# A change to a kernel

A Trainium2 kernel in Tile for eight cores. Each change is traced through the code before it is run; then its result is given, and at the end why.

## The inputs

From the reference program:

~~~python
D_MODEL = 1024
BATCH = 1
SEQ = 256
DEPTH = 2
CTX_LEN = 256
GRID_W = 64
ATTN_WIDTH = D_MODEL // 2
RWKV_WIDTH = D_MODEL - ATTN_WIDTH
ATTN_QK_DIM = 64
ATTN_V_DIM = 2 * ATTN_QK_DIM
ATTN_HEADS = ATTN_WIDTH // ATTN_V_DIM
ROPE_THETA = 10000.0
Q_BLOCK = 128
SUBLN_EPS = 1e-5
RWKV_HEAD = 64
RWKV_HEADS = RWKV_WIDTH // RWKV_HEAD
DECAY_LORA = 32
AAA_LORA = 32
MV_LORA = 32
GATE_LORA = 96
LNX_EPS = 64e-5
IN_SIZES = (ATTN_WIDTH, ATTN_WIDTH, ATTN_WIDTH,
            RWKV_WIDTH, RWKV_WIDTH, RWKV_WIDTH,
            2 * DECAY_LORA, 2 * AAA_LORA, GATE_LORA)
N_IN = sum(IN_SIZES)
D_FF = 2816
N_EXPERTS = 8
TOP_K = 2
D_FF_EXPERT = 3584
NORM_EPS = 1e-6
kernel_name = "hybrid_diffattn_rwkv7_moe_dit"
~~~

The reference program's inputs, by name, type and shape, before any split over the cores:

~~~text
x: bfloat16 [1, 256, 1024]
c: bfloat16 [1, 1024]
ctx: bfloat16 [1, 256, 1024]
c_ctx: bfloat16 [1024]
ada_w: bfloat16 [2, 1024, 6144]
ada_b: bfloat16 [2, 6144]
norm1_g: bfloat16 [2, 1024]
norm2_g: bfloat16 [2, 1024]
w_in: bfloat16 [2, 1024, 3296]
w_out: bfloat16 [2, 1024, 1024]
diff_lambda: bfloat16 [2, 4, 64]
subln_g: bfloat16 [2, 128]
rwkv_mu: bfloat16 [2, 3, 2, 512]
rwkv_w0: bfloat16 [2, 2, 512]
rwkv_w2: bfloat16 [2, 2, 32, 512]
rwkv_a0: bfloat16 [2, 2, 512]
rwkv_a2: bfloat16 [2, 2, 32, 512]
rwkv_v0: bfloat16 [1, 512]
rwkv_v1: bfloat16 [1, 512, 32]
rwkv_v2: bfloat16 [1, 32, 512]
rwkv_g2: bfloat16 [2, 96, 512]
rwkv_k_k: bfloat16 [2, 512]
rwkv_k_a: bfloat16 [2, 512]
rwkv_r_k: bfloat16 [2, 512]
lnx_w: bfloat16 [2, 512]
lnx_b: bfloat16 [2, 512]
ffn_w1: bfloat16 [1, 1024, 2816]
ffn_w3: bfloat16 [1, 1024, 2816]
ffn_w2: bfloat16 [1, 2816, 1024]
router_w: bfloat16 [1, 1024, 8]
exp_w1: bfloat16 [1, 8, 1024, 3584]
exp_w3: bfloat16 [1, 8, 1024, 3584]
exp_w2: bfloat16 [1, 8, 3584, 1024]
final_g: bfloat16 [1024]
~~~

## The kernel

This version passes the check below. Parts that the changes do not touch are left out, as marked.

~~~python
import contextlib
import math
import ml_dtypes
import numpy as np
import concourse.bass as bass
from concourse import mybir
BF = mybir.dt.bfloat16
HF = mybir.dt.float16
F32 = mybir.dt.float32
F32R = mybir.dt.float32r
I32 = mybir.dt.int32
A = mybir.AluOpType
F = mybir.ActivationFunctionType
AX = mybir.AxisListType
CAPS = (96, 112, 128, 144, 160, 176, 208, 256)
GROUPS = [list(range(8))]
KAPPA = -math.exp(-0.5)
HEADS8 = ("core_a", "core_b", "hbm")
def input_shard_spec():
    s = HEADS8
    return {
        "rwkv_w0": (None, None, s),
# ... lines 23 to 40 left out
def _tables():
    p = np.arange(128)
    P, Q = np.meshgrid(p, p, indexing="ij")
    chunk = (P // 64) == (Q // 64)
    blk = (P // 16) == (Q // 16)
    lt, le, gt, ge = P < Q, P <= Q, P > Q, P >= Q
    mfull = np.stack([np.stack([lt & chunk, le & chunk]), np.stack([gt & chunk, ge & chunk])])
    m16t = np.stack([lt & blk, gt & blk])
    m16 = np.stack([gt & blk, lt & blk])
    ml = np.stack([gt & chunk & ~blk, lt & chunk & ~blk])
    ident = np.eye(128)
    cen = np.concatenate([ident, ident - ((P // 64) == (Q // 64)) / 64.0], axis=1)
    rot = np.zeros((128, 128))
    for b in range(0, 128, 32):
        for j in range(16):
            rot[b + j + 16, b + j] = -1.0
            rot[b + j, b + j + 16] = 1.0
    tri = (P < Q).astype(float)
    iota = np.broadcast_to(np.arange(256), (128, 256))
    cols = [
        mfull.transpose(2, 0, 1, 3).reshape(128, 512),
        m16t.transpose(1, 0, 2).reshape(128, 256),
        m16.transpose(1, 0, 2).reshape(128, 256),
        ml.transpose(1, 0, 2).reshape(128, 256),
        rot,
        tri,
        iota,
        cen,
    ]
    bft = np.concatenate([c.astype(np.float32) for c in cols], axis=1)
    inv = 10000.0 ** (-np.arange(0, 32, 2, dtype=np.float32) / 32)
    t = np.arange(256)
    row, col = (t // 64).astype(np.float32), (t % 64).astype(np.float32)
    dims = np.arange(64)
    ang = np.where((dims < 32)[:, None], row[None, :], col[None, :]) * inv[dims % 16][:, None]
    cos, sin = np.cos(ang), np.sin(ang)
    f32t = np.concatenate([np.tile(cos, (2, 1)), np.tile(sin, (2, 1))], axis=1)
    return bft.astype(ml_dtypes.bfloat16), f32t.astype(np.float32), ident.astype(ml_dtypes.bfloat16)
def kernel(tc, ins, outs):
    Kernel(tc, ins, outs).run()
class Kernel:
    def __init__(self, tc, ins, outs):
        self.tc, self.nc, self.ins, self.out = tc, tc.nc, ins, outs[0]
        self.n = 0
        self.stack = contextlib.ExitStack()
        self.tanhs, self.lnset, self.lnlast = [], None, None
    def T(self, pool, shape, dt, tag, bufs=None):
        self.n += 1
        key = (getattr(pool, "name", id(pool)), tag)
        kw = {} if bufs is None else {"bufs": bufs}
        return pool.tile(list(shape), dt, name=f"{tag}_{self.n}", tag=tag, **kw)
    def PS(self, tag, shape=(128, 512), dt=F32, bufs=None):
        bufs = {"n0": 3, "n1": 3}.get(tag, bufs)
        return self.T(self.psum, shape, dt, tag, bufs)
    def exchange(self, pairs, **kw):
        tc = self.tc
        with tc.collective(replica_groups=GROUPS, shared_outs=[o for o, _ in pairs], sems=len(pairs)) as cc:
            incs = [cc.remote_dma_broadcast_einops(o, i, remote_sem=s, **kw) for s, (o, i) in zip(cc.sems, pairs)]
            for s, inc, (o, _) in zip(cc.sems, incs, pairs):
                cc.wait_inc(s, inc, acquire=[o])
    def gather(self, *pairs):
        self.exchange(pairs, repeat="R p f -> S p R f")
    def a2a(self, *pairs):
        self.exchange(pairs, rearrange="R P S F -> S P R F")
    def warm(self, n, after, tag="pj"):
        ps = self.PS(tag)
        for j in range(n):
            i = self.nc.tensor.matmul(ps[:], lhsT=self.onesb[:], rhs=self.mfull, start=j == 0, stop=j == n - 1)
            if j == 0:
                self.nosync(i, *after)
    def nosync(self, later, *earlier):
        for e in earlier:
            if e is not None:
                self.after(later, e, sync=False)
    def logexp(self):
        i = self.nc.scalar.preload_act_table_set("natural_log_exp_and_others")
        self.nosync(i, *self.tanhs)
        self.tanhs = []
        self.lnset = i
    def tanh(self, out, in_, **kw):
        i = self.nc.scalar.activation(out=out, in_=in_, func=F.Tanh, **kw)
        self.tanhs.append(i)
        if self.lnlast is not None:
            self.nosync(i, self.lnlast)
        return i
    def rsqrt(self, out, in_, scale, eps):
        bias = 0.0 if eps is None else self.eps[eps][: out.shape[0], :]
        i = self.nc.scalar.activation(out=out, in_=in_, func=F.Ln, scale=scale, bias=bias)
        self.nosync(i, self.lnset)
        self.lnlast = self.nc.scalar.activation(out=out, in_=out, func=F.Exp, scale=-0.5)
    def run(self):
        tc = self.tc
        with tc.sbuf_pool(name="per", bufs=1) as per:
            self.per = per
            pscm = tc.psum_pool(name="ps", bufs=2)
            self.psum = pscm.__enter__()
            with tc.sbuf_pool(name="ffn", bufs=1) as self.ffnp:
                with tc.sbuf_pool(name="l0", bufs=1) as self.wp:
                    adap = tc.sbuf_pool(name="adap", bufs=1, side="right")
                    self.adap = adap.__enter__()
                    with tc.sbuf_pool(name="emb", bufs=1) as self.emb:
                        self.setup()
                    def between():
                        self.own_tokens()
                        yield
                        yield from self.setup2()
                        adap.__exit__(None, None, None)
                        self.wl1 = self.enter(tc.sbuf_pool(name="wl1", bufs=1, side="right"))
                        self.layer1_tiles()
                    with tc.sbuf_pool(name="o0", bufs=1) as op:
                        with tc.sbuf_pool(name="m0", bufs=1) as pool:
                            self.mixer(0, pool, op, between)
                        self.mixer_out(0, op)
                self.ewp = self.enter(tc.sbuf_pool(name="ewp", bufs=1, side="right"))
                self.layer0()
            with tc.sbuf_pool(name="o1", bufs=1) as op:
                with tc.sbuf_pool(name="m1", bufs=1, reuse_waits="tile") as pool:
                    H1 = self.norm_gather(pool, 1, 0, 64, "h1")
                    self.h = lambda k, s: H1[k // 4][:, :, k % 4, 32 * s : 32 * s + 32]
                    self.hall = lambda k: H1[k // 4][:, :, k % 4, :].rearrange("p r (s t) -> p s r t", s=2)
                    self.mixer(1, pool, op)
                with tc.sbuf_pool(name="moe", bufs=1, reuse_waits="tile") as self.mp:
                    self.moe_buffers()
                    self.mixer_out(1, op)
                    H3 = self.norm_gather(self.mp, 1, 1, 32, "h3")
                    pscm.__exit__(None, None, None)
                    with tc.psum_pool(name="mps", bufs=1, reuse_waits="tile") as self.psum:
                        self.moe(H3)
                    with tc.psum_pool(name="fps", bufs=1, reuse_waits="tile") as self.psum:
                        self.combine()
            self.stack.close()
    def enter(self, cm):
        return self.stack.enter_context(cm)
    def load(self, out, in_, after=None):
        i = self.nc.sync.dma_start(out=out, in_=in_)
        if after is not None:
            self.after(i, after)
        return i
    def after(self, later, earlier, sync=True):
        cls = mybir.DependencyClass.Sync if sync else mybir.DependencyClass.NoSync
        info = mybir.DependencyInfo(cls, mybir.DependencyReason.DATA)
        self.tc.add_manual_dep(later.ins, earlier.ins.name, info, reason="paced load")
    def setup(self):
        nc, ins, per, wp = self.nc, self.ins, self.per, self.wp
        T = self.T
# ... lines 186 to 188 left out
        self.half = half
        g, sd = nc.gpsimd.dma_start, nc.scalar.dma_start
        bft, f32t, ident = _tables()
        bfd, f32d, idd = (nc.inline_tensor(x, name=n) for x, n in ((bft, "bft"), (f32t, "f32t"), (ident, "idt")))
# ... lines 193 to 220 left out
        v = nc.vector
        onesb = T(per, [128, 128], BF, "onesb")
        onesr = T(per, [128, 128], F32R, "onesr")
        idf = T(per, [128, 128], F32, "idf")
# ... lines 225 to 230 left out
        for e in (1e-6, 1e-5, 64e-5):
            t = T(per, [128, 1], F32, f"eps{len(self.eps)}")
            v.memset(t[:], e)
            self.eps[e] = t
        v.memset(onesb[:], 1.0)
        v.tensor_copy(out=onesr[:], in_=onesb[:])
        v.tensor_copy(out=idh[:], in_=idt[:])
        v.tensor_copy(out=idf[:], in_=idt[:])
        for d in range(2):
            v.tensor_copy(out=id2[64 * d : 64 * d + 64, :], in_=idt[64 * d : 64 * d + 64, 64 * d : 64 * d + 64])
        self.onesr, self.onesb, self.idf, self.idh, self.id2 = onesr, onesb, idf[:], idh, id2[:]
        pc = T(per, [128, 166], F32, "pc")
        pa = self.PS("n0", (128, 32), BF)
        nc.tensor.transpose(pa[:], raA[:], self.idb[0:32, 0:32])
        v.tensor_copy(out=pc[:, 0:32], in_=pa[:])
# ... lines 246 to 250 left out
        self.tanh(th[:], pc[:, 0:16].rearrange("p (s k) -> p s k", s=2), scale=0.5)
        self.logexp()
        v.tensor_scalar(out=th[:], in0=th[:], scalar1=0.5, scalar2=0.5, op0=A.mult, op1=A.add)
        for s in range(2):
# ... lines 255 to 258 left out
        M = T(per, [128, 2, 6, 8, 2], F32, "M")
# ... lines 260 to 263 left out
        self.gather((rc1[:], pay1[:]))
        pa = self.PS("n1", (128, 96), BF)
        nc.tensor.transpose(pa[:], rab[:], self.idb[0:96, 0:96])
        v.tensor_copy(out=pc[:, 70:166], in_=pa[:])
# ... lines 268 to 283 left out
        self.load(cf[:], f32d[:], first)
        self.mfull = cb[:, 0:512]
        self.m16t, self.m16, self.ml = cb[:, 512:768], cb[:, 768:1024], cb[:, 1024:1280]
        self.rotm, self.trim, self.iota = cb[:, 1280:1408], cb[:, 1408:1536], cb[:, 1536:1792]
# ... lines 288 to 310 left out
        self.win, self.wo, self.ffn = [w0], [wo0], (f1, f3, f2)
        pa = self.PS("n0", (128, 38), BF)
        nc.tensor.transpose(pa[:], raB[:], self.idb[0:38, 0:38])
        pb = self.PS("n1", (64, 64), BF)
        nc.tensor.transpose(pb[:, 0:19], rb[0:19, :], self.idb[0:19, 0:19])
        v.tensor_copy(out=pc[:, 32:70], in_=pa[:])
# ... lines 317 to 339 left out
    def diags(self, l, pool):
        nc, T, der, ph = self.nc, self.T, self.der, self.ph
        for j in (1, 2, 0):
            t = T(pool, [128, 3, 128], HF, f"mixd{l}{j}")
            c = 6 * l + 2 * j
            for i, co in enumerate((der[:, 3 * l + j : 3 * l + j + 1], ph[:, c : c + 1], ph[:, c + 1 : c + 2])):
                x = (nc.gpsimd if l else nc.vector).tensor_scalar(out=t[:, i, :], in0=self.idh[:], scalar1=co, scalar2=None, op0=A.mult)
                if l:
                    self.nosync(x, self.bhlast)
            self.mixd[l, j] = t
    def setup2(self):
        nc, ins, per, wp, T = self.nc, self.ins, self.per, self.wp, self.T
# ... lines 352 to 354 left out
        li = [0.8 - 0.6 * math.exp(-0.3 * l) for l in range(2)]
        nc.gpsimd.dma_start(out=dl[:].rearrange("p l a b n -> p (l a b n)"), in_=ins["diff_lambda"].rearrange("l a n -> (l a n)").unsqueeze(0).to_broadcast([128, 512]))
        dm = T(self.adap, [128, 2, 2, 64], F32, "dm")
        nc.gpsimd.tensor_tensor(out=dm[:].rearrange("p l a n -> p (l a) n"), in0=dl[:, :, :, 0, :].rearrange("p l a n -> p (l a) n"), in1=dl[:, :, :, 1, :].rearrange("p l a n -> p (l a) n"), op=A.mult)
        ls = T(self.adap, [128, 4], F32, "ls")
        red = v.tensor_reduce(out=ls[:], in_=dm[:].rearrange("p l a n -> p (l a) n"), axis=AX.X, op=A.add)
        self.after(red, self.hlast, sync=False)
        nc.scalar.activation(out=ls[:], in_=ls[:], func=F.Exp)
        nlam = T(per, [128, 2], F32, "nlam")
# ... lines 364 to 383 left out
        for j, co in enumerate((c0v[:], mv[:, 0, :], mv[:, 1, :])):
            nc.gpsimd.tensor_tensor(out=dv[:, :, 32 * j : 32 * j + 32], in0=v1[:], in1=co.unsqueeze(2).to_broadcast([128, 4, 32]), op=A.mult)
        wvt = T(self.adap, [128, 4, 128], BF, "wvt")
        tp = self.PS("pj", (128, 512), BF)
# ... lines 388 to 410 left out
        em = T(self.per, [128, 8, 96], HF, "em")
        nc.gpsimd.tensor_copy(out=em[:], in_=rc2[:, :, 20:68].bitcast(HF))
        self.em = em
        self.coef(0, 1)
        self.coef(1, 0)
        self.coef(1, 1)
    def layer1_tiles(self):
        self.win.append(self.T(self.wl1, [128, 8, 800], BF, "win1"))
        self.wo.append(self.T(self.wl1, [128, 8, 1024], BF, "wo1"))
    def load_layer1(self, gate):
        self.load_win(self.wl1, 1, gate, gate, self.win[1])[1]()
    def load_wout1(self, gate):
        self.load(self.wo[1][:], self.ins["w_out"][1].rearrange("(k p) n -> p k n", p=128), gate)
    def expert_prefetch(self):
        self.ew = [self.ins[f"exp_w{i}"][0, 0] for i in (1, 3, 2)]
        self.wt = [self.T(self.ewp, [128, 4096], BF, f"ew{j}") for j in range(8)]
    def chunk_loads(self, lo, hi, gate):
        for j in range(lo, hi):
            self.chunk_load(j, j, gate)
    def moe_buffers(self):
        self.wt += [self.T(self.mp, [128, 4096], BF, f"ew{j}") for j in range(8, 12)]
    def chunk(self, j, slot):
        w = self.wt[slot][:]
        return w.rearrange("p (k n) -> p k n", k=4 if j % 3 == 2 else 8)
    def chunk_load(self, j, slot, gate=None):
        f, w = divmod(j, 3)
        src = self.ew[w]
        src = src[f * 512 : f * 512 + 512, :] if w == 2 else src[:, f * 512 : f * 512 + 512]
        self.load(self.chunk(j, slot), src.rearrange("(k p) n -> p k n", p=128), gate)
    def coef(self, l, which):
        nc = self.nc
        M, g = self.M, (self.g1, self.g2)[which]
        a = self.T(self.per, [128, 8, 2], F32, f"coef{l}{which}")
        nc.vector.tensor_scalar(out=a[:], in0=M[:, l, 3 * which + 1], scalar1=1.0, scalar2=None, op0=A.add)
        i = nc.vector.tensor_tensor(out=a[:], in0=a[:], in1=g[:, 8 * l : 8 * l + 8].unsqueeze(2).to_broadcast([128, 8, 2]), op=A.mult)
        self.AB[l, which] = (a, M[:, l, 3 * which])
        return i
    def modmm(self, sc, ada, t0, nt, dst):
        nc = self.nc
        ps = self.PS("pj")
        for j in range(nt):
            for k in range(8):
                nc.tensor.matmul(ps[:, 4 * j : 4 * j + 4], lhsT=ada[:, k, (t0 + j) * 128 : (t0 + j + 1) * 128], rhs=sc[:, k, :], start=k == 0, stop=k == 7)
        st = self.T(self.per, [128, 12, 4], F32, "mst", 2)
        nc.vector.tensor_copy(out=st[:, 0:nt, :].rearrange("p t c -> p (t c)"), in_=ps[:, 0 : 4 * nt])
        return nc.vector.tensor_tensor(out=dst.rearrange("p (t s) -> p t s", s=2), in0=st[:, 0:nt, 0:2], in1=st[:, 0:nt, 2:4], op=A.add)
    def load_win(self, pool, l, a1=None, a2=None, w=None):
        W = self.ins["w_in"][l].rearrange("(k p) n -> p k n", p=128)
        pid, half = self.pid, self.half
        w = w or self.T(pool, [128, 8, 800], BF, f"win{l}")
        G = W[:, :, 0:3072].rearrange("p k (g n) -> p k g n", n=512)
        self.load(w[:, :, 448:672], W[:, :, 3072:3296], a1)
# ... lines 463 to 465 left out
        def rest():
            self.nc.gpsimd.tensor_copy(out=w[:, :, 320:384], in_=w[:, :, 256:320])
            self.nc.gpsimd.tensor_copy(out=w[:, :, 192:256], in_=w[:, :, 128:192])
        return w, rest
    def load_head_small(self, l):
        nc, ins, per, T = self.nc, self.ins, self.per, self.T
        g = nc.gpsimd.dma_start
        if l == 0:
            self.lora, self.gw, self.lnx = [], [], []
        t = T(per, [128, 256], BF, f"lora{l}")
        nc.gpsimd.memset(t[:], 0.0)
        for d in range(2):
            g(out=t[32 * d : 32 * d + 32, 64 * d : 64 * d + 64], in_=ins["rwkv_w2"][l, d])
# ... lines 479 to 497 left out
        nc, wp, T = self.nc, self.wp, self.T
# ... lines 499 to 537 left out
    def own_tokens(self):
        nc, T, pid = self.nc, self.T, self.pid
        xown = self.xown
        X = T(self.per, [128, 8, 64], F32, "X")
        tp = self.PS("pj", (128, 8, 64), BF)
        for k in range(8):
            nc.tensor.transpose(tp[:, k, :], xown[:, k * 128 : k * 128 + 128], self.idb[0:64, 0:64])
        nc.scalar.copy(out=X[:], in_=tp[:])
        self.X = X
    def proj(self, l, c0, m, lo=0, halves=False, tag="pj"):
        nc = self.nc
        ps = self.PS(tag)
# ... lines 550 to 559 left out
    def proj2(self, l, c0):
        ps = self.PS("pj")
        w = self.win[l]
        for k in range(8):
            self.nc.tensor.matmul(ps[:], lhsT=w[:, k, c0 : c0 + 128], rhs=self.hall(k), start=k == 0, stop=k == 7)
            if k == 3:
                yield
        return ps
    def attn_proj(self, l, st):
        nc, wk, T = self.nc, self.sk, self.T
# ... lines 570 to 595 left out
        nc, wk, T = self.nc, self.sk, self.T
# ... lines 597 to 624 left out
    def mix(self, pool, ps, l, j, lo=0, hi=512, tag="pj"):
        nc = self.nc
        x = self.T(pool, [128, 512], HF, "mx")
        nc.scalar.copy(out=x[:, lo:hi], in_=ps[:, lo:hi])
        o = self.PS(tag)
        d = self.mixd[l, j]
        nc.tensor.matmul(o[:, lo:hi], lhsT=d[:, 0, :], rhs=x[:, lo:hi], start=True, stop=False)
        for c in range(lo, hi, 256):
            nc.tensor.matmul(o[:, c + 1 : c + 256], lhsT=d[:, 1, :], rhs=x[:, c : c + 255], start=False, stop=False)
            nc.tensor.matmul(o[:, c : c + 255], lhsT=d[:, 2, :], rhs=x[:, c + 1 : c + 256], start=False, stop=c + 256 >= hi)
        return o
    def sigmoid(self, out, in_, bias=0.0):
        act = self.nc.scalar.activation
        i = act(out=out, in_=in_, func=F.Exp, scale=-1.0, bias=bias)
        self.nosync(i, self.lnset)
        act(out=out, in_=out, func=F.Ln, bias=1.0)
        self.lnlast = act(out=out, in_=out, func=F.Exp, scale=-1.0)
    def rwkv_prep(self, l, R):
        nc, wk, T = self.nc, self.wk, self.T
        v, ph, der = nc.vector, self.ph, self.der
        g = nc.gpsimd
        def W(tag, dt=F32, rows=128, n=512):
            return T(wk if tag in keep else self.pk, [rows, n], dt, tag, 1)
        keep = {"bT", "kT_", "bh", "kh", "ah", "kd", "At", "Rr", "e2"}
        mm = nc.tensor.matmul
# ... lines 650 to 696 left out
        PC = T(wk, [128, 8], F32, "PC")
# ... lines 698 to 721 left out
    def rwkv_prep2(self, l, R):
        nc, wk, T, sk = self.nc, self.wk, self.T, self.sk
        v, g, ph, der = nc.vector, nc.gpsimd, self.ph, self.der
        mm = nc.tensor.matmul
# ... lines 726 to 755 left out
        VC = R["Vt"]
# ... lines 757 to 773 left out
        g.tensor_copy(out=R["gs"][:, lo_:], in_=gx[:, lo_:])
        g.memset(R["S"][:, 0, :], 0.0)
    def rwkv_seg(self, l, s, need_y, R):
        nc, wk, T = self.nc, self.sk, self.T
        v = nc.vector
        mm = nc.tensor.matmul
        AA = (R["At"], R["Rr"])
        tok = lambda i: slice(256 * s + 128 * i, 256 * s + 128 * i + 128)
        tag = f"n{s}"
        NB = lambda: self.PS(tag)
        na = 2 if need_y else 1
        hs = [slice(0, 64), slice(64, 128)]
        def inter(lhs, rhs, n):
            out = []
            for d in range(2):
                b = NB()
                for i in range(2):
                    mm(b[:, 256 * i : 256 * i + n], lhsT=lhs(hs[d], i), rhs=rhs(hs[d], i), start=True, stop=True)
                out.append(b[:].rearrange("p (i a t) -> p i a t", i=2, a=2))
            return out
        DT = T(wk, [128, 2, 2, 128], HF, "DT", 2)
# ... lines 795 to 802 left out
        def cross(a):
            out = []
            for d in range(2):
                b = NB()
                for j in range(2):
                    for i in range(2):
                        mm(b[:, 256 * j + 128 * i : 256 * j + 128 * i + 128], lhsT=key[j][hs[d], tok(i)], rhs=AA[a][hs[d], tok(i)], start=True, stop=True)
                out.append(b[:].rearrange("p (j i t) -> p j i t", j=2, i=2))
            return out
# ... lines 812 to 814 left out
        Y = T(wk, [128, 4, 128], HF, "Y1", 3)
        nc.gpsimd.tensor_tensor(out=Y[:], in0=DT[:].rearrange("p d i t -> p (d i) t"), in1=two(self.idh[:], 4), op=A.add)
        yield
        raw = T(wk, [128, 4, 128], F32, "raw", 2)
# ... lines 819 to 821 left out
        for d in range(2):
            v.tensor_tensor(out=ak[:, d], in0=b1[d][:, 1], in1=two(mf[:, d, 0, :]), op=A.mult)
            nc.scalar.copy(out=raw[:, 2 * d : 2 * d + 2], in_=b3[d][:, :, 0, :])
            nc.gpsimd.tensor_tensor(out=Lm[:, d], in0=raw[:, 2 * d : 2 * d + 2], in1=two(d2(self.ml)[:, d]), op=A.mult)
        yield
        def level(lev, Y, Pc, Pt):
# ... lines 828 to 830 left out
            NP = T(wk, [128, 4, 128], HF, "NP", 3)
            nc.scalar.copy(out=cat(NP), in_=ps[:])
            NT = None
            if lev < 2:
# ... lines 835 to 837 left out
                NT = T(wk, [128, 4, 128], HF, "NT", 3)
# ... lines 839 to 842 left out
            Z = T(wk, [128, 4, 128], HF, "Y1", 3)
# ... lines 844 to 854 left out
        BK = T(wk, [128, 2, 2, 128], HF, "BK", 2)
# ... lines 856 to 875 left out
        M = T(wk, [128, 4, 128], HF, "Mm", 2)
# ... lines 877 to 882 left out
        def step(x, add):
            ps = NB()
            if add is not None:
                mm(ps[:], lhsT=self.idh[:], rhs=cat(add), start=True, stop=False)
            for j in range(4):
                mm(ps[:, j * 128 : j * 128 + 128], lhsT=M[:, j, :], rhs=x[:, j, :], start=add is None, stop=add is None or j == 3)
            return ps
        yield
# ... lines 891 to 897 left out
        Z = T(wk, [128, 4, 128], HF, "NT", 3)
# ... lines 899 to 901 left out
        WU = T(wk, [128, 2, 2, 2, 64], HF, "WU", 2)
# ... lines 903 to 908 left out
        for c in range(2):
            h = hs[c]
            ps = NB()
            for i in range(2):
                o = 128 * i
                mm(ps[:, o : o + 128], lhsT=dk(WU[h, 0, i]), rhs=BK[h, i, 0, :], start=True, stop=True)
                o += 256
                mm(ps[:, o : o + 128], lhsT=BK[h, i, 0, :], rhs=dk(WU[h, 1, i]), start=True, stop=False)
                mm(ps[:, o : o + 128], lhsT=BK[h, i, 1, :], rhs=R["V"][h, i, s, :].unsqueeze(1).to_broadcast([64, 2, 64]), start=False, stop=True)
            gh.append(ps[:].rearrange("p (g i d k) -> p g i d k", g=2, i=2, d=2))
        base = 4 * s
        dp = R["dPC"][:, base : base + 4, :].rearrange("p (i c) k -> p c i k", c=2)
        for d in range(2):
            h = hs[d]
            bd = self.BD[h, base : base + 4, 64 * d : 64 * d + 64].rearrange("p (i c) k -> p c i k", c=2)
            hh = R["H"][h, base : base + 4, :].rearrange("p (i c) k -> p c i k", c=2)
# ... lines 925 to 951 left out
    def rwkv_out(self, l, R, snd):
        nc, wk, T = self.nc, self.sk, self.T
        v, g = nc.vector, nc.gpsimd
        mm = nc.tensor.matmul
        segs = range(l, 2)
        n = 2 * len(segs)
        yp = self.PS("n0")
        gp = self.PS("n1")
        V = R["V"]
        for s in segs:
            WU, ri = R["seg", s]
            for i in range(2):
                q = 2 * (s - l) + i
                o = yp[:, q * 64 : q * 64 + 64]
                tk = slice(256 * s + 128 * i, 256 * s + 128 * i + 128)
                mm(gp[:, q * 64 : q * 64 + 64], lhsT=R["gs"][:, tk], rhs=self.gw[l][:], start=True, stop=True)
                mm(gp[:, 256 + q : 257 + q], lhsT=R["rr"][:, tk], rhs=self.rkb[:, l : l + 1], start=True, stop=True)
                for c in range(2):
                    mm(yp[64 * c : 64 * c + 64, q * 64 : q * 64 + 64], lhsT=R["QT"][:, 2 * s + i, 64 * c : 64 * c + 64], rhs=R["Sc"][:, 4 * s + 2 * i + c, :], start=True, stop=False)
                for d in range(2):
                    mm(o, lhsT=ri[:, d, 1, i, :], rhs=V[:, i, s, :], start=False, stop=False)
                    mm(o, lhsT=ri[:, d, 0, i, :], rhs=WU[:, 1, i, d, :], start=False, stop=d == 1)
        bc = lambda x: x.unsqueeze(2).to_broadcast([128, n, 64])
        ln = self.lnx[l]
# ... lines 976 to 985 left out
        g.tensor_tensor(out=ga[:], in0=ga[:], in1=ln[:, 0, :].unsqueeze(1).to_broadcast([128, n, 64]), op=A.mult)
        y3 = yp[:, 0 : 64 * n].rearrange("p (q k) -> p q k", k=64)
        sq = T(wk, [128, n, 64], BF, "ysq")
        vs = T(wk, [128, n], F32, "yvs")
        yc = T(wk, [128, n, 64], F32, "yc")
        nc.scalar.activation(out=sq[:], in_=y3, func=F.Square)
        v.tensor_tensor(out=yc[:], in0=y3, in1=ga[:], op=A.mult)
        v.tensor_reduce(out=vs[:], in_=sq[:], axis=AX.X, op=A.add)
        self.rsqrt(vs[:], vs[:], 1.0 / 64, 64e-5)
# ... lines 995 to 998 left out
        v.tensor_tensor(out=ob[:, :, l:2, :].rearrange("p i s k -> p s i k"), in0=yc[:].rearrange("p (s i) k -> p s i k", i=2), in1=pre[:].rearrange("p (s i) k -> p s i k", i=2), op=A.add)
        tp = self.PS("n0", (128, 256), HF)
        for i in range(2):
            nc.tensor.transpose(tp[:, i * 128 : i * 128 + 128], ob[:, i].rearrange("p s k -> p (s k)"), self.idh)
        nc.scalar.copy(out=snd[:], in_=tp[:].rearrange("p (r t) -> p r t", t=32))
    def mixer(self, l, pool, op, between=None):
        nc, T, tc = self.nc, self.T, self.tc
# ... lines 1006 to 1010 left out
        R = {}
        with tc.sbuf_pool(name=f"pk{l}", bufs=1, reuse_waits="tile") as self.pk:
            self.rwkv_prep(l, R)
        def attn_all():
            yield from self.attn_proj(l, st)
            for s in range(l, 2):
                yield from self.attn(l, st, s, sa)
            self.a2a((ra[:], sa[:]))
            yield from self.wout_attn(l, op, ra, na)
        def seg(s):
            yield from self.rwkv_seg(l, s, s >= l, R)
            if s == 0:
                yield from self.rwkv_chain(0, 0, R)
        with tc.sbuf_pool(name=f"sk{l}", bufs=1, reuse_waits="tile") as self.sk:
            gens = [(0, seg(0)), (0, seg(1)), (0, self.rwkv_prep2(l, R)), (2, attn_all())]
            if between is not None:
                gens.append((6, between()))
            n = 0
            while gens:
                for x in list(gens):
                    if x[0] <= n and next(x[1], gens) is gens:
                        gens.remove(x)
                n += 1
# ... lines 1034 to 1036 left out
    def mixer_out(self, l, op):
        na = 64 if l == 0 else 32
        rr = self.T(op, [128, 8, 32], HF, "rrc")
        self.a2a((rr[:], self.sr[:]))
        self.wout_rwkv(l, op, rr, na)
    def wout_attn(self, l, pool, ra, na):
        nc, T = self.nc, self.T
# ... lines 1044 to 1050 left out
        st = self.PS("pj")
        nc.tensor.matmul(st[:, 0 : 4 * na], lhsT=self.onesb[:], rhs=sq[:].rearrange("p a t -> p (a t)"), start=True, stop=True)
        rb = T(pool, [128, 4 * na], F32, "orb")
        self.rsqrt(rb[:], st[:, 0 : 4 * na], 1.0 / 128, 1e-5)
# ... lines 1055 to 1062 left out
        for hf in range(2):
            self.resid(pool, l, 2, ps[:, 4 * na * hf : 4 * na * hf + 4 * na], na, hf)
    def wout_rwkv(self, l, pool, rr, na):
        nc, T = self.nc, self.T
        rv = rr[:].rearrange("p (a m) f -> p a m f", m=2)
        ob = T(pool, [128, 4, na], HF, "obr")
        eng = [nc.scalar.copy, nc.vector.tensor_copy, nc.gpsimd.tensor_copy, nc.scalar.copy]
        for s in range(l, 2):
            o = 32 * (s - l)
# ... lines 1072 to 1076 left out
        for hf in range(2):
# ... lines 1078 to 1082 left out
    def seg_bc(self, t, na, hf):
        t = t[:, 4 * hf : 4 * hf + 4, :]
        if na == 64:
            return t.unsqueeze(3).to_broadcast([128, 4, 2, 32])
        return t[:, :, 1:2].to_broadcast([128, 4, 32])
    def xview(self, t, na):
        if na == 64:
            return t.rearrange("p k (s t) -> p k s t", s=2)
        return t
    def xhalf(self, na, hf):
        return self.X[:, 4 * hf : 4 * hf + 4, 64 - na : 64]
    def resid(self, pool, l, typ, ps, na, hf):
        nc = self.nc
        t = self.T(pool, [128, 4, na], F32, "rsd", 2)
        X = self.xhalf(na, hf)
        psv = ps.rearrange("p (k t) -> p k t", k=4)
        nc.vector.tensor_tensor(out=self.xview(t[:], na), in0=self.xview(psv, na), in1=self.seg_bc(self.M[:, l, typ], na, hf), op=A.mult)
        nc.vector.tensor_tensor(out=X, in0=X, in1=t[:], op=A.add)
    def norm(self, pool, na, a, b, outs):
        nc, T = self.nc, self.T
        ps = self.PS("n0")
        xs = []
        for hf in range(2):
            X = self.xhalf(na, hf)
            sq = T(pool, [128, 4, na], BF, "nsq", 2)
            nc.scalar.activation(out=sq[:], in_=X, func=F.Square)
            x = T(pool, [128, 4, na], F32, "nxs", 2)
            nc.gpsimd.tensor_tensor(out=self.xview(x[:], na), in0=self.xview(X, na), in1=a(hf), op=A.mult)
            xs.append(x)
            for k in range(4):
                self.normmm = nc.tensor.matmul(ps[:, 0:na], lhsT=self.onesb[:], rhs=sq[:, k, :], start=hf == 0 and k == 0, stop=hf == 1 and k == 3)
        rb = T(pool, [128, na], F32, "nrb")
        self.rsqrt(rb[:], ps[:, 0:na], 1.0 / 1024, 1e-6)
        for hf in range(2):
            x = xs[hf]
            nc.vector.tensor_tensor(out=x[:] if b is not None else outs[hf], in0=x[:], in1=rb[:].unsqueeze(1).to_broadcast([128, 4, na]), op=A.mult)
            if b is not None:
                nc.vector.tensor_tensor(out=self.xview(outs[hf], na), in0=self.xview(x[:], na), in1=b(hf), op=A.add)
    def norm_mod(self, pool, l, which, na, outs):
        a, b = self.AB[l, which]
        self.norm(pool, na, lambda hf: self.seg_bc(a[:], na, hf), lambda hf: self.seg_bc(b, na, hf), outs)
    def norm_gather(self, pool, l, which, na, tag):
        h = [self.T(pool, [128, 4, na], HF, f"{tag}s{i}") for i in range(2)]
        H = [self.T(pool, [128, 8, 4, na], HF, f"{tag}g{i}") for i in range(2)]
        self.norm_mod(pool, l, which, na, [x[:] for x in h])
        self.warm(12, [self.normmm], "n1")
        self.gather(*((H[i][:].rearrange("p r k t -> p r (k t)"), h[i][:].rearrange("p k t -> p (k t)")) for i in range(2)))
        return H
    def layer0(self):
        nc, tc, T = self.nc, self.tc, self.T
        with tc.sbuf_pool(name="f0", bufs=1, reuse_waits="tile") as pool:
            H2 = self.norm_gather(pool, 0, 1, 64, "h2")
            f1, f3, f2 = self.ffn
            g = T(pool, [128, 3, 512], HF, "fg")
            for f in range(3):
                m = 128 if f < 2 else 96
                pa, pb = self.PS("n0"), self.PS("n1")
                for w, ps in ((f1, pa), (f3, pb)):
                    for k in range(8):
# ... lines 1142 to 1148 left out
                nc.vector.scalar_tensor_tensor(out=g[:m, f, :], in0=th[:m], scalar=0.5, in1=pb[:m, :], op0=A.mult, op1=A.mult)
            self.logexp()
            snd = [T(pool, [128, 8, 4, 64], HF, f"fsnd{hf}") for hf in range(2)]
            rcv = [T(pool, [128, 8, 4, 64], HF, f"frcv{hf}") for hf in range(2)]
# ... lines 1153 to 1155 left out
                    for f in range(3):
                        m = 128 if f < 2 else 96
                        nc.tensor.matmul(ps[:], lhsT=f2[:m, f, (4 * hf + d) * 128 : (4 * hf + d + 1) * 128], rhs=g[:m, f, :], start=f == 0, stop=f == 2)
                    (nc.scalar.copy if d % 2 else nc.vector.tensor_copy)(out=snd[hf][:, :, d, :], in_=ps[:].rearrange("p (r t) -> p r t", r=8))
            flat = lambda x: x[:].rearrange("p r d t -> p r (d t)")
            self.a2a(*((flat(rcv[i]), flat(snd[i])) for i in range(2)))
            for hf in range(2):
                ps = self.PS("pj")
                for r in range(8):
                    x = nc.tensor.matmul(ps[:, 0:256], lhsT=self.idb, rhs=rcv[hf][:, r].rearrange("p d t -> p (d t)"), start=r == 0, stop=r == 7)
                self.resid(pool, 0, 5, ps[:, 0:256], 64, hf)
    def moe(self, H):
        tc, nc, T, mp = self.tc, self.nc, self.T, self.mp
        v = nc.vector
        mm = nc.tensor.matmul
        Hk = T(mp, [128, 8, 256], HF, "Hk")
        for i in range(2):
            v.tensor_copy(out=Hk[:, 4 * i : 4 * i + 4, :].rearrange("p k (r t) -> p r k t", r=8), in_=H[i][:])
        Hv = lambda t, k: Hk[:, k, 128 * t : 128 * t + 128]
        lp = self.PS("y2")
        for t in range(2):
            for k in range(8):
                mm(lp[:, 16 * t : 16 * t + 9], lhsT=Hv(t, k), rhs=self.rwt[:, k, :], start=k == 0, stop=k == 7)
        lg = T(mp, [128, 2, 9], F32, "lg")
        first = v.tensor_copy(out=lg[:], in_=lp[:, 0:32].rearrange("p (t e) -> p t e", t=2)[:, :, 0:9])
        for j in range(9, 12):
            self.chunk_load(j, j, first)
        htm = T(mp, [128, 2, 1024], HF, "htm")
        for t in range(2):
            tp = self.PS(f"y{t}", (128, 1024), HF)
            for k in range(8):
                nc.tensor.transpose(tp[:, k * 128 : k * 128 + 128], Hv(t, k), self.idh)
            nc.scalar.copy(out=htm[:, t, :], in_=tp[:])
        mx = T(mp, [128, 2, 8], F32, "mx")
        for t in range(2):
            v.max(out=mx[:, t, :], in_=lg[:, t, 0:8])
        sel = T(mp, [128, 2], F32, "sel")
        selb = T(mp, [128, 2], BF, "selb")
        v.tensor_tensor(out=sel[:], in0=lg[:, :, 8], in1=mx[:, :, 1], op=A.is_ge)
        v.tensor_copy(out=selb[:], in_=sel[:])
        pp = self.PS("y3")
        mm(pp[:, 0:1], lhsT=self.trim, rhs=selb[:, 0:1], start=True, stop=True)
        mm(pp[:, 1:2], lhsT=self.onesb[:], rhs=selb[:, 0:1], start=True, stop=False)
        mm(pp[:, 1:2], lhsT=self.trim, rhs=selb[:, 1:2], start=False, stop=True)
        mm(pp[:, 2:3], lhsT=self.onesb[:], rhs=selb[:, 0:1], start=True, stop=False)
        mm(pp[:, 2:3], lhsT=self.onesb[:], rhs=selb[:, 1:2], start=False, stop=True)
        pos = T(mp, [128, 2], F32, "pos")
        cnt = T(mp, [1, 1], I32, "cnt")
        cmp = T(mp, [1, 8], F32, "cmp")
        nf = T(mp, [1, 1], F32, "nf")
        v.tensor_copy(out=nf[:], in_=pp[0:1, 2:3])
        v.tensor_scalar(out=cmp[:, 0:5], in0=self.iota[0:1, 96:161:16], scalar1=nf[:], scalar2=None, op0=A.is_lt)
        v.tensor_scalar(out=cmp[:, 5:7], in0=self.iota[0:1, 176:209:32], scalar1=nf[:], scalar2=None, op0=A.is_lt)
        v.tensor_reduce(out=nf[:], in_=cmp[:, 0:7], axis=AX.X, op=A.add)
        v.tensor_copy(out=cnt[:], in_=nf[:])
        v.tensor_copy(out=pos[:], in_=pp[:, 0:2])
        idx = nc.values_load(cnt[0:1, 0:1], min_val=0, max_val=len(CAPS) - 1)
        tc.switch_hint({e: idx for e in mybir.ALL_ENGINES}, len(CAPS), "tokens")
        PM = T(mp, [128, 2, 256], HF, "PM")
        for t in range(2):
            v.tensor_scalar(out=PM[:, t, :], in0=self.iota, scalar1=pos[:, t : t + 1], scalar2=sel[:, t : t + 1], op0=A.is_equal, op1=A.mult)
        self.snd = [T(mp, [128, 8, 4, 32], BF, f"msnd{i}") for i in range(2)]
        hs = T(mp, [128, 8, 256], HF, "hs")
        self.pick(htm, PM, hs, 0, 128)
        i = nc.scalar.preload_act_table_set("exp_and_others")
        self.nosync(i, self.lnlast)
        self.lnlast = i
        g0 = T(mp, [128, 4, 256], BF, "g0")
        self.up(0, 0, 4, hs[:, :, 0:128], 128, g0[:, :, 0:128])
        self.warm(10, [self.upmm], "y3")
        for i in tc.Switch(idx, len(CAPS), hint="tokens"):
            self.experts(CAPS[i], htm, PM, lg, mx, hs, g0)
    def pick(self, htm, PM, hs, o, n):
        per = max(d for d in (1, 2, 4, 8) if d * n <= 512)
        for j, k0 in enumerate(range(0, 8, per)):
            gp = self.PS("g", bufs=4)
            for k in range(per):
                for t in range(2):
                    self.nc.tensor.matmul(gp[:, k * n : k * n + n], lhsT=htm[:, t, (k0 + k) * 128 : (k0 + k + 1) * 128], rhs=PM[:, t, o : o + n], start=t == 0, stop=t == 1)
            (self.nc.scalar.copy if j % 2 else self.nc.vector.tensor_copy)(out=hs[:, k0 : k0 + per, o : o + n], in_=gp[:, 0 : per * n].rearrange("p (k t) -> p k t", k=per))
    def gates(self, lg, mx, PM):
        nc, T, mp = self.nc, self.T, self.mp
        v = nc.vector
        ex = T(mp, [128, 2, 2], F32, "ex")
        v.tensor_tensor(out=ex[:, 0, :], in0=lg[:, :, 8], in1=mx[:, :, 0], op=A.subtract)
        v.tensor_tensor(out=ex[:, 1, :], in0=mx[:, :, 1], in1=mx[:, :, 0], op=A.subtract)
        nc.scalar.activation(out=ex[:], in_=ex[:], func=F.Exp)
        cb = T(mp, [128, 2], F32, "cmb")
        v.tensor_scalar(out=cb[:], in0=ex[:, 1, :], scalar1=1.0, scalar2=None, op0=A.add)
        v.reciprocal(out=cb[:], in_=cb[:])
        v.tensor_tensor(out=cb[:], in0=cb[:], in1=ex[:, 0, :], op=A.mult)
        PW = T(mp, [128, 2, 256], HF, "PW")
        for t in range(2):
            v.tensor_scalar(out=PW[:, t, :], in0=PM[:, t, :], scalar1=cb[:, t : t + 1], scalar2=None, op0=A.mult)
        return PW
    def up(self, f, m0, nm, h, n, out):
        nc, T, mp = self.nc, self.T, self.mp
        v = nc.vector
        ps = [self.PS("g", bufs=4) for _ in range(2)]
        for i in range(2):
            w = self.chunk(3 * f + i, (3 * f + i) % 12)
            for m in range(nm):
                for k in range(8):
                    self.upmm = nc.tensor.matmul(ps[i][:, m * n : m * n + n], lhsT=w[:, k, (m0 + m) * 128 : (m0 + m + 1) * 128], rhs=h[:, k, :], start=k == 0, stop=k == 7)
        pa, pb = (p[:, 0 : nm * n].rearrange("p (m t) -> p m t", m=nm) for p in ps)
        th = T(mp, [128, 512], F32, "eth", 2)[:, 0 : nm * n].rearrange("p (m t) -> p m t", m=nm)
        self.tanh(th, pa, scale=0.5)
        v.scalar_tensor_tensor(out=th, in0=th, scalar=1.0, in1=pa, op0=A.add, op1=A.mult)
        v.scalar_tensor_tensor(out=out, in0=th, scalar=0.5, in1=pb, op0=A.mult, op1=A.mult)
    def experts(self, n, htm, PM, lg, mx, hs, g0):
        nc, T, mp = self.nc, self.T, self.mp
        v = nc.vector
        mm = nc.tensor.matmul
        blocks = [(o, min(128, n - o)) for o in range(0, n, 128)]
        per = 4 if n <= 128 else 2
        wide = n > 128
        if wide:
            self.pick(htm, PM, hs, 128, n - 128)
        PT = []
        def weights():
            PW = self.gates(lg, mx, PM)
            for b, (o, m) in enumerate(blocks):
                tp = self.PS("g", (128, 256), HF, bufs=4)
                for t in range(2):
                    nc.tensor.transpose(tp[:m, t * 128 : t * 128 + 128], PW[:, t, o : o + m], self.idh)
                pt = T(mp, [128, 256], HF, f"PT{b}")
                nc.scalar.copy(out=pt[:m], in_=tp[:m])
                PT.append(pt)
        dper = 512 // n
        y = [self.PS(f"y{j}") for j in range(-(-8 // dper) if wide else 2)]
        for f in range(7):
            w2 = self.chunk(3 * f + 2, (3 * f + 2) % 12)
            for m0 in range(0, 4, per):
                if f:
                    gb = T(mp, [128, 512], BF, "egb", 2)[:, 0 : per * n].rearrange("p (m t) -> p m t", m=per)
                    self.up(f, m0, per, hs[:, :, 0:n], n, gb)
                else:
                    if wide and m0 == 0:
                        self.up(0, 0, 4, hs[:, :, 128:n], n - 128, g0[:, :, 128:n])
                    gb = g0[:, m0 : m0 + per, 0:n]
                for m in range(per):
                    start, stop = f == 0 and m0 + m == 0, f == 6 and m0 + m == 3
                    g = gb[:, m, :]
                    if wide:
                        for d in range(8):
                            o = d % dper * n
                            mm(y[d // dper][:, o : o + n], lhsT=w2[:, m0 + m, d * 128 : d * 128 + 128], rhs=g, start=start, stop=stop)
                    else:
                        for hf in range(2):
                            mm(y[hf][:n, :], lhsT=g, rhs=w2[:, m0 + m, hf * 512 : hf * 512 + 512], start=start, stop=stop)
            if f == 0:
                weights()
            for j in range(12 + 3 * f, min(15 + 3 * f, 21)):
                self.chunk_load(j, j - 12)
        cp = [nc.scalar.copy, v.tensor_copy]
        ys = [T(mp, [128, 1024], BF, f"eys{b}") for b in range(len(blocks))]
        if wide:
            yt = T(mp, [128, 8, 256], BF, "yt")
            for j, t in enumerate(y):
                e = min(8, dper * j + dper)
                cp[j % 2](out=yt[:, dper * j : e, 0:n], in_=t[:, 0 : (e - dper * j) * n].rearrange("p (d t) -> p d t", t=n))
            for b, (o, c) in enumerate(blocks):
                tp = self.PS("g", (128, 1024), BF, bufs=4)
                for d in range(8):
                    nc.tensor.transpose(tp[:c, d * 128 : d * 128 + 128], yt[:, d, o : o + c], self.idb)
                for hf in range(2):
                    cp[hf](out=ys[b][:c, 512 * hf : 512 * hf + 512], in_=tp[:c, 512 * hf : 512 * hf + 512])
        else:
            for hf in range(2):
                cp[hf](out=ys[0][:n, 512 * hf : 512 * hf + 512], in_=y[hf][:n, :])
        for k in range(4):
            op = self.PS("g", bufs=4)
            for i in range(2):
                for b, (o, c) in enumerate(blocks):
                    mm(op[:, 256 * i : 256 * i + 256], lhsT=ys[b][:c, (2 * k + i) * 128 : (2 * k + i + 1) * 128], rhs=PT[b][:c], start=b == 0, stop=b == len(blocks) - 1)
            dst = self.snd[k // 2][:, :, 2 * (k % 2) : 2 * (k % 2) + 2, :]
            cp[1 - k % 2](out=dst, in_=op[:].rearrange("p (k r t) -> p r k t", k=2, r=8))
    def combine(self):
        self.logexp()
        nc, T, tc, mp = self.nc, self.T, self.tc, self.mp
        mm = nc.tensor.matmul
        rcv = [T(mp, [128, 8, 4, 32], BF, f"mrcv{i}") for i in range(2)]
        flat = lambda x: x[:].rearrange("p r d t -> p r (d t)")
        self.a2a(*((flat(rcv[i]), flat(self.snd[i])) for i in range(2)))
        for hf in range(2):
            ps = self.PS(f"c{hf}")
            for r in range(8):
                mm(ps[:, 0:128], lhsT=self.idb, rhs=rcv[hf][:, r].rearrange("p d t -> p (d t)"), start=r == 0, stop=r == 7)
            self.resid(mp, 1, 5, ps[:, 0:128], 32, hf)
        fin = T(mp, [128, 8, 32], BF, "fin")
        gf = lambda hf: self.gf[:, 4 * hf : 4 * hf + 4].unsqueeze(2).to_broadcast([128, 4, 32])
        self.norm(mp, 32, gf, None, [fin[:, 0:4, :], fin[:, 4:8, :]])
        ot = T(mp, [32, 1024], BF, "ot")
        for hf in range(2):
            tp = self.PS(f"t{hf}", (32, 512), BF)
            for k in range(4):
                nc.tensor.transpose(tp[:, k * 128 : k * 128 + 128], fin[:, 4 * hf + k, :], self.idb)
            (nc.vector.tensor_copy if hf else nc.scalar.copy)(out=ot[:, 512 * hf : 512 * hf + 512], in_=tp[:])
        OT = [self.wt[i][0:32, :].rearrange("p (r d) -> p r d", r=8) for i in range(2)]
        self.gather(*((OT[i], ot[:, 512 * i : 512 * i + 512]) for i in range(2)))
        for i in range(2):
            nc.sync.dma_start(out=self.out[0].rearrange("(r p) d -> p r d", p=32)[:, :, 512 * i : 512 * i + 512], in_=OT[i])
~~~

## The check

Each version is built for the chip and then run in the instruction-level simulator with its race detector on. The run must end, and the outputs must be finite and agree with the reference within bounds. A version can fail by a data race, a semaphore race, a deadlock, NaN or inf, wrong values, a read of memory that it has not written, or a refusal by the build. The simulator fills memory that was never written with NaN and refuses most reads of bytes that still belong to an earlier tile. Tile gives a tile its slot at its first write; tiles of one tag take their slots in the order in which the code first writes them, while other ready work may be reordered; a deadlock over slots is found when the kernel is built.

## Change 1, to the kernel above

~~~diff
--- before.py
+++ after.py
@@ -90,7 +90,7 @@
         kw = {} if bufs is None else {"bufs": bufs}
         return pool.tile(list(shape), dt, name=f"{tag}_{self.n}", tag=tag, **kw)
     def PS(self, tag, shape=(128, 512), dt=F32, bufs=None):
-        bufs = {"n0": 3, "n1": 3}.get(tag, bufs)
+        bufs = {"n0": 3, "n1": 3, "g": 4}.get(tag, bufs)
         return self.T(self.psum, shape, dt, tag, bufs)
     def exchange(self, pairs, **kw):
         tc = self.tc
@@ -1198,7 +1198,8 @@
         mm(pp[:, 1:2], lhsT=self.onesb[:], rhs=selb[:, 0:1], start=True, stop=False)
         mm(pp[:, 1:2], lhsT=self.trim, rhs=selb[:, 1:2], start=False, stop=True)
         mm(pp[:, 2:3], lhsT=self.onesb[:], rhs=selb[:, 0:1], start=True, stop=False)
-        mm(pp[:, 2:3], lhsT=self.onesb[:], rhs=selb[:, 1:2], start=False, stop=True)
+        ppmm = mm(pp[:, 2:3], lhsT=self.onesb[:], rhs=selb[:, 1:2], start=False, stop=True)
+        self.warm(4, [ppmm], "g")
         pos = T(mp, [128, 2], F32, "pos")
         cnt = T(mp, [1, 1], I32, "cnt")
         cmp = T(mp, [1, 8], F32, "cmp")
@@ -1216,15 +1217,24 @@
             v.tensor_scalar(out=PM[:, t, :], in0=self.iota, scalar1=pos[:, t : t + 1], scalar2=sel[:, t : t + 1], op0=A.is_equal, op1=A.mult)
         self.snd = [T(mp, [128, 8, 4, 32], BF, f"msnd{i}") for i in range(2)]
         hs = T(mp, [128, 8, 256], HF, "hs")
+        self.zero = T(mp, [128, 128], BF, "zero")
+        nc.gpsimd.memset(self.zero[:], 0.0)
         self.pick(htm, PM, hs, 0, 128)
         i = nc.scalar.preload_act_table_set("exp_and_others")
         self.nosync(i, self.lnlast)
         self.lnlast = i
-        g0 = T(mp, [128, 4, 256], BF, "g0")
-        self.up(0, 0, 4, hs[:, :, 0:128], 128, g0[:, :, 0:128])
-        self.warm(10, [self.upmm], "y3")
+        gs = [T(mp, [128, 4, 256], BF, f"g{f}") for f in range(2)]
+        for f in range(2):
+            self.up(f, 0, 4, hs[:, :, 0:128], 128, gs[f][:, :, 0:128])
+        y = [self.PS(f"y{j}") for j in range(2)]
+        w2 = self.chunk(2, 2)
+        for m in range(4):
+            for hf in range(2):
+                x = mm(y[hf][:], lhsT=gs[0][:, m, 0:128], rhs=w2[:, m, hf * 512 : hf * 512 + 512], start=m == 0, stop=False)
+                if m == hf == 0:
+                    self.nosync(x, self.upmm)
         for i in tc.Switch(idx, len(CAPS), hint="tokens"):
-            self.experts(CAPS[i], htm, PM, lg, mx, hs, g0)
+            self.experts(CAPS[i], htm, PM, lg, mx, hs, gs, y)
     def pick(self, htm, PM, hs, o, n):
         per = max(d for d in (1, 2, 4, 8) if d * n <= 512)
         for j, k0 in enumerate(range(0, 8, per)):
@@ -1262,7 +1272,7 @@
         self.tanh(th, pa, scale=0.5)
         v.scalar_tensor_tensor(out=th, in0=th, scalar=1.0, in1=pa, op0=A.add, op1=A.mult)
         v.scalar_tensor_tensor(out=out, in0=th, scalar=0.5, in1=pb, op0=A.mult, op1=A.mult)
-    def experts(self, n, htm, PM, lg, mx, hs, g0):
+    def experts(self, n, htm, PM, lg, mx, hs, gs, y):
         nc, T, mp = self.nc, self.T, self.mp
         v = nc.vector
         mm = nc.tensor.matmul
@@ -1282,31 +1292,43 @@
                 nc.scalar.copy(out=pt[:m], in_=tp[:m])
                 PT.append(pt)
         dper = 512 // n
-        y = [self.PS(f"y{j}") for j in range(-(-8 // dper) if wide else 2)]
+        if wide:
+            y = y + [self.PS(f"y{j}") for j in range(2, -(-8 // dper))]
+            for t in y:
+                mm(t[:], lhsT=self.zero[:], rhs=self.mfull, start=True, stop=False)
+        self.tanhs = []
         for f in range(7):
             w2 = self.chunk(3 * f + 2, (3 * f + 2) % 12)
             for m0 in range(0, 4, per):
-                if f:
+                if f > 1:
                     gb = T(mp, [128, 512], BF, "egb", 2)[:, 0 : per * n].rearrange("p (m t) -> p m t", m=per)
                     self.up(f, m0, per, hs[:, :, 0:n], n, gb)
                 else:
                     if wide and m0 == 0:
-                        self.up(0, 0, 4, hs[:, :, 128:n], n - 128, g0[:, :, 128:n])
-                    gb = g0[:, m0 : m0 + per, 0:n]
+                        self.up(f, 0, 4, hs[:, :, 128:n], n - 128, gs[f][:, :, 128:n])
+                    gb = gs[f][:, m0 : m0 + per, 0:n]
                 for m in range(per):
                     start, stop = f == 0 and m0 + m == 0, f == 6 and m0 + m == 3
+                    if f == 0 and not wide:
+                        continue
                     g = gb[:, m, :]
                     if wide:
                         for d in range(8):
                             o = d % dper * n
-                            mm(y[d // dper][:, o : o + n], lhsT=w2[:, m0 + m, d * 128 : d * 128 + 128], rhs=g, start=start, stop=stop)
+                            mm(y[d // dper][:, o : o + n], lhsT=w2[:, m0 + m, d * 128 : d * 128 + 128], rhs=g, start=False, stop=stop and (d % dper == dper - 1 or d == 7))
                     else:
                         for hf in range(2):
-                            mm(y[hf][:n, :], lhsT=g, rhs=w2[:, m0 + m, hf * 512 : hf * 512 + 512], start=start, stop=stop)
+                            mm(y[hf][:n, :], lhsT=g, rhs=w2[:, m0 + m, hf * 512 : hf * 512 + 512], start=False, stop=False)
             if f == 0:
                 weights()
             for j in range(12 + 3 * f, min(15 + 3 * f, 21)):
                 self.chunk_load(j, j - 12)
+        if not wide:
+            for t in y:
+                mm(t[:, 0:1], lhsT=self.zero[:], rhs=self.mfull[:, 0:1], start=False, stop=True)
+        i = nc.scalar.preload_act_table_set("natural_log_exp_and_others")
+        self.nosync(i, *self.tanhs)
+        self.tanhs = []
         cp = [nc.scalar.copy, v.tensor_copy]
         ys = [T(mp, [128, 1024], BF, f"eys{b}") for b in range(len(blocks))]
         if wide:
@@ -1331,7 +1353,7 @@
             dst = self.snd[k // 2][:, :, 2 * (k % 2) : 2 * (k % 2) + 2, :]
             cp[1 - k % 2](out=dst, in_=op[:].rearrange("p (k r t) -> p r k t", k=2, r=8))
     def combine(self):
-        self.logexp()
+        self.lnset = None
         nc, T, tc, mp = self.nc, self.T, self.tc, self.mp
         mm = nc.tensor.matmul
         rcv = [T(mp, [128, 8, 4, 32], BF, f"mrcv{i}") for i in range(2)]
~~~

### Trace

1. Inventory, in the diff's order.
- `PS`: tag `g` now always gets four buffers.
- `moe`: the last `pp` matmul is named `ppmm`, and `self.warm(4, [ppmm], "g")` follows it. This takes a PSUM tile of tag `g`.
- `moe`: a new SBUF tile `zero` [128,128] BF, memset on GpSimd.
- `moe`: `g0` becomes `gs`, with tags `g0` and `g1`. `up` runs for f = 0 and 1. The warm on `y3` goes, and eight matmuls into `y0`/`y1` come before the `Switch`, with `stop=False`.
- `experts`: takes `gs, y`. The wide branch adds `y2`, `y3` and a zero matmul per bank. Loop conditions and start/stop flags change, and closing matmuls and an activation table preload are added.
- `combine`: `self.logexp()` becomes `self.lnset = None`.

2. PSUM banks of pool `mps`. The tags are `y0`, `y1`, `y2`, `y3` with one buffer each and `g` with four, so 8 banks of 2 KiB, exactly the 8 the Trainium skill's PSUM page gives. Without the dictionary entry, `warm` would call `PS("g")` with no `bufs`; the entry makes it agree with the explicit `bufs=4` elsewhere. In `fps` the tags are `c0`, `c1`, three `n0`, `t0`, `t1`, which is 7 and unaffected.

3. Does the new warm tile block slot order on `g`? It is first written after `ppmm`, needs only `onesb` and `mfull`, and nobody reads it, so its release depends on its four matmuls alone. The next `g` tiles are the two of `pick` (n=128, per=4, k0=0 and 4), which need `PM`, hence `pos`, hence `pp`. Then `up(0)` takes two and `up(1)` takes two. `up(1)` needs slots freed by the copies of `pick` and by the DVE reads in `up(0)`; none of these waits on anything later. No cycle.

4. Are the weights for `up(1)` present? It reads `self.chunk(3, 3)` and `self.chunk(4, 4)`, with f=1, i=0 and 1. The early matmuls read `self.chunk(2, 2)`. Slots 0 to 7 come from `expert_prefetch`; their load calls are in omitted lines, but the loop in `experts` begins its own loads at 12, and `moe` itself loads 9 to 11, so chunks 2 to 5 must come from the earlier calls either way. They are read later in the old code under the same slots, and Tile tracks the load-to-read dependence for a read at this point as well.

5. Shapes of the early y matmuls. `lhsT=gs[0][:, m, 0:128]` is [128,128] BF; `w2` has j=2, so `k=4` and the view is [128,4,1024]. `rhs` for hf=1 is columns 512 to 1023. The output is [128,512] fp32, one bank. m=0 has start for hf=0 and hf=1 in two different banks, so neither clears the other. m=3 accumulates. `gs[0]` columns 0 to 127 are all written by `up`, with `out` [128,4,128]. The slots of `y0` and `y1` were held by the transposes; their readers are `nc.scalar.copy(out=htm[:, t, :], in_=tp[:])`, and `htm` is needed by `pick` earlier still. `self.nosync(x, self.upmm)` points at a matmul already traced, on the same PE queue.

6. Narrow branch, n=96, 112, 128. At f=0, `continue` skips the four m; contribution f=0 is already in `y`. `weights()` still runs, since it lies outside the m loop. At f=1, `gb = gs[1][:, 0:4, 0:n]`, valid columns. It writes `y[hf][:n, :]` with start False: the bits were set for all 128 rows and 512 columns by step 5, so it adds. At f=2 to 6, `up` makes `egb`. Rows n to 127 hold only f=0 sums and are not read: `in_=y[hf][:n, :]`. Seven contributions, none doubled.

7. What closes the group? The last matmul has `stop=False`, then `mm(t[:, 0:1], lhsT=self.zero[:], rhs=self.mfull[:, 0:1], start=False, stop=True)` adds 0 to column 0 over 128 rows. Does a stop on one column leave the rest unreadable? The PSUM page says `last_mm` behaves as 0x0 with no observable effect. The printed `mix` also stops on `o[:, c : c + 255]`, which omits column 511 and the first segment, and is then read. The close overlaps column 0 of the accumulating matmuls and the copies read it, so both orders are tracked.

8. Wide branch, n=144. dper=3, so three banks; `range(2, 3)` adds `y2`. For n=176, 208, 256, dper=2, and `y2`, `y3` are added. Their earlier tiles `lp` and `pp` were read by `lg`, `nf`, `pos` before the switch. Zeroing: `mm(t[:], lhsT=self.zero[:], rhs=self.mfull, start=True, stop=False)` is [128,128] by [128,512], giving zeros with bits set over the full bank. It discards the early f=0 sums, whose layout is tokens by rows, and f=0 is not skipped here. Every later matmul has start False and adds. Restarting `y0` while its early group was not stopped: on the chip `first_mm` clears bits and overwrites, and MATMULs complete in program order, so there the value is 0. Does `y = y + [...]` alter the caller's list across branches? It builds a new list.

9. Were the removed per-d starts needed? With start on each d, d=1 would clear the bits of d=0 in the same bank. The new form has one start per bank. Stop falls on d%3==2 or d==7 at f=6, m=3: d=2, 5, 7 for three banks, one each.

10. Wide f=1: `self.up(f, 0, 4, hs[:, :, 128:n], n - 128, gs[f][:, :, 128:n])` at m0=0 writes all four m, read at m0=0 and 2. Slots: after f=0 the loads 12 to 14 go to slots 0 to 2; f=1 reads slots 3, 4, 5, replaced only after f=1. `pick` has filled `hs` 128:n. In the narrow branch the loads into slots 0 to 2 wait for the readers before the switch, as tile dependencies.

11. Does `zero` get written before use? `nc.gpsimd.memset(self.zero[:], 0.0)` precedes `pick`; it is SBUF, so legal on GpSimd. All products with `mfull` are finite zeros.

12. Activation tables. `self.tanhs = []` starts each branch; tanhs for f≥2 are collected and the closing preload is placed after them. The gates' `Exp` has no direct edge to it, but the scalar page puts exp in `natural_log_exp_and_others` too. Copies are in every set. On leaving any branch ln and exp are active, so `rsqrt` in `combine` with `lnset = None` skips the hint (`if e is not None`) and finds Ln. Each branch refers to its own tanhs, not another branch's.

13. Space: `g1` adds 2048 bytes and `zero` 256 per partition. The total cannot be formed from the printed lines.

14. Weighing. The riskiest new access is the accumulation into `y` across the switch; `start=m == 0` over 128 rows closes the narrow case and the zero matmul the wide one. What remains is the unseen space total and a possible check on groups left open. The forecast is that the version runs and agrees with the reference.

Verdict before the run: it passes the check (chance of passing: 79 in 100).

### Result

The version passed the check.

## Why change 1 passed

A near version deadlocked:

~~~text
concourse.bass_interp.DeadlockException: Deadlock detected!
Tile y0_713_4284 (needed by I-4357, InstMatmult from kernel.py::1314) is waiting for a slot of tag 'y0' of pool 'mps' (bufs=1); all of that tag's slots are held by y0_620_2911.
Tile y1_714_4285 (needed by I-4360, InstMatmult from kernel.py::1314) is waiting for a slot of tag 'y1' of pool 'mps' (bufs=1); all of that tag's slots are held by y1_621_2912.
Tile egb_737_4631 (needed by I-4669, InstTensorScalarPtr from kernel.py::1272) is waiting for a slot of tag 'egb' of pool 'moe' (bufs=2); all of that tag's slots are held by egb_729_4518, egb_733_4573.
[cut]
~~~

From that version to this one:

~~~diff
--- before.py
+++ after.py
@@ -1218,4 +1218,6 @@
         self.snd = [T(mp, [128, 8, 4, 32], BF, f"msnd{i}") for i in range(2)]
         hs = T(mp, [128, 8, 256], HF, "hs")
+        self.zero = T(mp, [128, 128], BF, "zero")
+        nc.gpsimd.memset(self.zero[:], 0.0)
         self.pick(htm, PM, hs, 0, 128)
         i = nc.scalar.preload_act_table_set("exp_and_others")
@@ -1292,5 +1294,7 @@
         dper = 512 // n
         if wide:
-            y = [self.PS(f"y{j}") for j in range(-(-8 // dper))]
+            y = y + [self.PS(f"y{j}") for j in range(2, -(-8 // dper))]
+            for t in y:
+                mm(t[:], lhsT=self.zero[:], rhs=self.mfull, start=True, stop=False)
         self.tanhs = []
         for f in range(7):
@@ -1312,12 +1316,15 @@
                         for d in range(8):
                             o = d % dper * n
-                            mm(y[d // dper][:, o : o + n], lhsT=w2[:, m0 + m, d * 128 : d * 128 + 128], rhs=g, start=start, stop=stop)
+                            mm(y[d // dper][:, o : o + n], lhsT=w2[:, m0 + m, d * 128 : d * 128 + 128], rhs=g, start=False, stop=stop and (d % dper == dper - 1 or d == 7))
                     else:
                         for hf in range(2):
-                            mm(y[hf][:n, :], lhsT=g, rhs=w2[:, m0 + m, hf * 512 : hf * 512 + 512], start=start, stop=stop)
+                            mm(y[hf][:n, :], lhsT=g, rhs=w2[:, m0 + m, hf * 512 : hf * 512 + 512], start=False, stop=False)
             if f == 0:
                 weights()
             for j in range(12 + 3 * f, min(15 + 3 * f, 21)):
                 self.chunk_load(j, j - 12)
+        if not wide:
+            for t in y:
+                mm(t[:, 0:1], lhsT=self.zero[:], rhs=self.mfull[:, 0:1], start=False, stop=True)
         i = nc.scalar.preload_act_table_set("natural_log_exp_and_others")
         self.nosync(i, *self.tanhs)
~~~

The place most likely to break was the wide arm's claim on `y0` and `y1`. Each has one slot in pool `mps`, and `moe` has already written both tiles before the `Switch`.

The near version asked for fresh ones with `y = [self.PS(f"y{j}") for j in range(-(-8 // dper))]`. Its message shows `y0_713_4284` and `y1_714_4285`, needed by I-4357 and I-4360, waiting while `y0_620_2911` and `y1_621_2912` hold the only slots. The instructions are three apart, which fits `dper` = 3 in the wide matmul. The held tiles are those from `moe`, as the tile numbers show: after 621 the three narrow arms create 30 tiles each and `pick` in the n=144 arm creates one, so that arm's `y0` and `y1` are 713 and 714. The narrow arms still write and read the held tiles; their exact release point is not printed. The `egb` wait is likely a consequence, since the matmuls that read the two held `egb` tiles write the same stalled `y` tiles.

The rule comes from the message: a new tile of a one-buffer tag waits until the old holder is released. Here `y = y + [self.PS(f"y{j}") for j in range(2, -(-8 // dper))]` reuses both and adds only `y2`, and `y3` where `dper` is 2.

Reuse brings in the f=0 sums in the narrow layout. On the chip `mm(t[:], lhsT=self.zero[:], rhs=self.mfull, start=True, stop=False)` overwrites them with zeros, and the later `start=False` matmuls add. Which arm the test ran is not printed.

On a chip. No chip run of this version is shown, and a pass in the simulator leaves that open.

The trace in hindsight. Step 8 comes nearest: it sees that `y0` is restarted in place and that `y2`, `y3` are free, but tests `y = y + [...]` only for list mutation, never for the slot that the near version could not get.

Step 3 is false in "and the DVE reads in `up(0)`": seven `g` tiles use four slots, so `up(1)`'s two, the sixth and seventh, need only three releases, those of the warm tile and the two of `pick`.

Step 8 also leaves out n=160, where `dper` is 3 as at n=144. Step 12 is incomplete in "tanhs for f≥2 are collected": in the wide arms those of `up` at f=0 and f=1 are collected too.

Step 4 rests on left-out load calls. Step 13's total was not formed; the build's acceptance settles it. Wide-arm values remain not run as far as printed.

To carry over. When a tile of a one-buffer tag is written before a `Switch` and handed to its arms, check that no arm asks for a fresh tile of that tag; if an arm reuses it instead, check that its old sums are cleared where the arm is not meant to add to them.
